# A change to a kernel

A Trainium2 kernel in raw Bass. Each change is traced through the code before it is run; then its result is given, and at the end why.

## The inputs

From the reference program:

~~~python
D_MODEL = 1024
BATCH = 1
SEQ = 1024
DEPTH = 1
CHUNK = 64
S5_WIDTH = 512
S5_GROUP = 16
S5_GROUPS = S5_WIDTH // S5_GROUP
S5_STATE = 64
CONV_WIDTH = 512
CONV_K = 3
ATTN_HEADS = 8
HEAD_DIM = 64
ATTN_WIDTH = ATTN_HEADS * HEAD_DIM
Q_BLOCK = 128
N_BRANCH = 3
MIX_WIDTH = S5_WIDTH + CONV_WIDTH + ATTN_WIDTH
D_FF = 4 * D_MODEL
IN_WIDTH = S5_WIDTH + 3 * CONV_WIDTH + 3 * ATTN_WIDTH + ATTN_HEADS + N_BRANCH * D_MODEL
EPS = 1e-6
NEG_INF = -1e30
N_HEADS = 4
MIX_W = N_HEADS * HEAD_DIM
N_BRANCH_2 = 4
ATT_LEFT_CHUNKS = 8
ATT_BAND = (ATT_LEFT_CHUNKS + 1) * CHUNK
REL_MAX = 256
REL_SIZE = REL_MAX + CHUNK
NEG_BIG = -1e30
HG_BLOCK = 16
LOG_FLOOR = 1e-30
GM_BLOCK = 128
GM_GROUPS = N_HEADS
GM_GROUP_W = MIX_W // GM_GROUPS
CONV_W = 4
LRU_C = 8.0
FFN_HIDDEN = ((8 * D_MODEL // 3 + 255) // 256) * 256
IN_SIZES = [MIX_W] * 11 + [N_BRANCH_2 * D_MODEL]
IN_COLS = sum(IN_SIZES)
_first_inputs = second_inputs
_narrow_inputs = second_inputs
def setup_inputs(seed=0):
    out = dict(first_inputs(seed))
    for name, value in second_inputs(seed + 1).items():
        if name != "x":
            out[name + "_2"] = value
    return out
def setup_inputs(seed=0):
    import zlib
    import numpy as np
    out = dict(_drawn_inputs(seed))
    spreads = {}
    factors = {'b_gate': 8.0,
     's5_a_re': 8.0,
     's5_b_re': 3.307,
     's5_b_im': 3.329,
     's5_c_re': 3.293,
     's5_c_im': 3.295}
    for name, (base, spread) in spreads.items():
        noise = np.random.default_rng([zlib.crc32(name.encode()), seed]).standard_normal(out[name].shape)
        drawn = base * np.exp(spread * noise) if base else spread * noise
        out[name] = __import__('jax').numpy.asarray(drawn.astype(out[name].dtype))
    for name, factor in factors.items():
        out[name] = (out[name] * factor).astype(out[name].dtype)
    return out
~~~

## The kernel

This version passes the check below. Parts that the changes do not touch are left out, as marked.

~~~python
import math
from contextlib import ExitStack, contextmanager
import numpy as np
import concourse.bass as bass
from concourse import mybir
from concourse.alu_op_type import AluOpType as ALU
P = 128
L = 1024
D = 1024
KT = D // P
HALF = 512
HD = 64
EPS = 1e-6
S5_G, S5_P, S5_H = 32, 64, 16
PAIRS = S5_G // 2
T = 8
CH = L // T
FOX_HEADS = 8
FF1 = 4096
# ... lines 20 to 22 left out
HID2 = 2816
# ... lines 24 to 33 left out
AQ, AK, AV, BQ, BF, BI, BG, CU, CV, DX, DG, GATE2 = 0, 2, 4, 6, 8, 10, 12, 14, 16, 18, 20, 22
# ... lines 35 to 46 left out
class Lane:
    def __init__(self, engine, sem, start):
        self.engine, self.sem = engine, sem
        self.n = start
        self.here = self.per = 0
        self.unit = 1
        COUNTERS.append(self)
        engine.sem_inc(sem, start)
    def after(self, *marks):
        for m in marks:
            if m is not None:
                self.engine.wait_ge(m[0], m[1])
        return self.engine
    def then(self, *marks):
        return self.after((self.sem, self.n), *marks)
    def mark(self, instruction):
        instruction.then_inc(self.sem, self.unit)
        self.n = self.n + self.unit
        self.here += self.unit
        return (self.sem, self.n)
    def last(self):
        return (self.sem, self.n)
    def turn_ago(self, mark):
        return (self.sem, mark[1] - self.per)
class Count(Lane):
    def __init__(self, sem, unit=16):
        self.sem, self.unit = sem, unit
        COUNTERS.append(self)
        self.n = self.here = self.per = 0
@contextmanager
def loop(nc, turns, per):
    start = {c: c.n for c in per}
    fixed = {c: c.n for c in COUNTERS if c not in per}
    with nc.Fori(0, turns) as i:
# ... lines 81 to 83 left out
        assert all(c.here == per[c] for c in per), [(c.sem.name, c.here) for c in per]
        assert all(c.n is fixed[c] for c in fixed), [c.sem.name for c in fixed if c.n is not fixed[c]]
    for c in per:
        c.n, c.per = start[c] + turns * per[c], 0
# ... lines 88 to 91 left out
def _build(nc, ctx, t, out):
    def sb(at, name, shape, dt=F32, line=LINE):
        fill = -(-(-nc.sbuf_base // 32) * 32) % line // 4
        if 4 * math.prod(shape[1:]) >= line and fill:
            at.enter_context(nc.sbuf_tensor(name + "_fill", [P, fill], F32))
        return at.enter_context(nc.sbuf_tensor(name, shape, dt))
    def sem(name):
        return ctx.enter_context(nc.semaphore(name))
    def scratch(name, shape):
        return nc.dram_tensor(name, shape, F32, kind="Internal").ap()
    proj1, proj2 = scratch("proj1", (N1, P, L)), scratch("proj2", (N2, P, L))
# ... lines 103 to 108 stand in the diff
    V = Lane(nc.vector, sem("vector"), 1024)
    A = Lane(nc.scalar, sem("scalar"), 1024)
    G = Lane(nc.gpsimd, sem("gpsimd"), 1024)
    PE = Lane(nc.tensor, sem("tensor"), 1024)
    load = Count(sem("load"))
    store = Count(sem("store"))
    loads = [Count(sem(f"load{n}")) for n in range(2)]
    stores = [Count(sem(f"store{n}")) for n in range(2)]
    outs = [Count(sem(f"out{n}")) for n in range(2)]
    x_in_sem = [Count(sem(f"x_in{n}")) for n in range(KT)]
    u_in = [Count(sem(f"u_in{n}")) for n in range(4)]
    s5_in = Count(sem("s5_in"))
    dl_in = Count(sem("dl_in"))
    lru_in = Count(sem("lru_in"))
    hg_in = [Count(sem(f"hg_in{n}")) for n in range(2)]
    glu_in = [Count(sem(f"glu_in{n}")) for n in range(2)]
    qk_in = Count(sem("qk_in"))
# ... lines 126 to 131 stand in the diff
        def __init__(self, tiles, n_tiles, points):
            self.tiles, self.n_tiles, self.points = tiles, n_tiles, points
            self.done = self.passed = 0
            self.base, self.ahead, self.aim = 0, 0.0, n_tiles
        def __enter__(self):
            background.append(self)
            return self
        def point(self, n):
# ... lines 140 to 175 left out
    raw = sb(ctx, "w_raw", [P, 2, KT * P])
    whi = sb(ctx, "w_hi", [P, 2, KT * P], F32R)
    wlo = sb(ctx, "w_lo", [P, 2, KT * P], F32R)
    pair = [ctx.enter_context(nc.psum_tensor(f"pair{i}", [P, L], F32)) for i in range(2)]
    wide = ctx.enter_context(nc.psum_tensor("wide", [P, L], F32))
    bank = [ctx.enter_context(nc.psum_tensor(f"bank{i}", [P, HALF], F32)) for i in (6, 7)]
    act_hi = sb(ctx, "act_hi", [P, KT, L], F32R)
    act_lo = sb(ctx, "act_lo", [P, KT, L], F32R)
    rs = sb(ctx, "rs", [P, L])
    def col(name, i):
        at = VEC[name][0]
        return vec[:, at + i:at + i + 1]
    vec_ready = load.mark(SP.dma_start(vec[:], t["vec"]))
    G.mark(G.then().memset(ident[:], 0.0))
    G.mark(G.then().affine_select(out=ident[:], in_=ident[:], compare_op=ALU.not_equal, fill=1.0, base=0,
                                  pattern=[[-1, P]], channel_multiplier=1))
    G.mark(G.then().memset(causal[:], 0.0))
    G.mark(G.then().affine_select(out=causal[:], in_=causal[:], compare_op=ALU.is_ge, fill=-1e30, base=0,
                                  pattern=[[-1, P]], channel_multiplier=1))
    ones_ready = G.mark(G.then().memset(ones[:], 1.0))
    s_raw = [sem("raw0"), sem("raw1")]
    s_whi = sem("whi")
    s_split = sem("split")
    s_mm = sem("mm")
    for s, e in ((s_whi, nc.scalar), (s_split, nc.gpsimd), (s_mm, nc.tensor)):
        e.sem_inc(s, 2)
    used = {"units": 0, "blocks": 0}
    def split_unit(b, slot, fills, pieces=1):
        nc.scalar.wait_ge(s_raw[slot], 16 * fills)
        nc.scalar.wait_ge(s_mm, b + 1)
        nc.scalar.copy(whi[:, slot, :], raw[:, slot, :]).then_inc(s_whi, 1)
        nc.gpsimd.wait_ge(s_whi, b + 3)
        n = KT * P // pieces
        for at in range(0, KT * P, n):
            last = nc.gpsimd.tensor_tensor(wlo[:, slot, at:at + n], raw[:, slot, at:at + n],
                                           whi[:, slot, at:at + n].bitcast(F32), ALU.subtract)
        last.then_inc(s_split, 1)
    def fetch_unit(b, slot):
        if not (isinstance(b, int) and b < 2):
            SP.wait_ge(s_split, b + 1)
        SP.dma_start(raw[:, slot, :], t["stream"][b]).then_inc(s_raw[slot], 16)
    for n in range(2):
        fetch_unit(n, n)
# ... lines 219 to 225 stand in the diff
            reads, out_pair = pair_read[at], pair[at]
            for k in range(tiles):
                n = o * tiles + k if packed else 8 * o + k
# ... lines 229 to 237 stand in the diff
                hi, lo = rhs(o, k)
                w_hi, w_lo = (x[:, slot, w * P:(w + 1) * P] for x in (whi, wlo))
                for n_pass, (wt, a) in enumerate(((w_hi, hi), (w_hi, lo), (w_lo, hi))):
                    for h in range(2):
                        last = nc.tensor.matmul(out_pair[:, h * HALF:(h + 1) * HALF], wt, a[:, h * HALF:(h + 1) * HALF],
                                                start=k == 0 and n_pass == 0, stop=k == tiles - 1 and n_pass == 2)
                if w == 7 or (not packed and k == tiles - 1):
                    last.then_inc(s_mm, 1)
                    ready = (s_mm, b + 3)
                elif k == tiles - 1:
                    ready = PE.mark(last)
                if ahead and (w == 7 or (not packed and k == tiles - 1)):
                    split_unit(b + 2, slot, i * (per_turn // 2) + ((base + n // 8 + 2) // 2 + 1))
                yield
            evict(i, o, out_pair, ready, reads.mark)
    def stage(turns, per_turn, n_out, tiles, rhs, evict, per=None, ahead=False):
        if ahead:
            b = used["units"] + 1
            split_unit(b, b % 2, b // 2 + 1)
        if turns == 1:
            for _ in products(0, used["units"], per_turn, n_out, tiles, rhs, evict):
                pass
        else:
            assert per_turn % 2 == 0 and n_out % 2 == 0
            per = dict(per or {})
            per.update({c: n_out // 2 for c in pair_read})
            with loop(nc, turns, per) as i:
                for _ in products(i, used["units"], per_turn, n_out, tiles, rhs, evict, ahead):
                    pass
        advance(turns * per_turn, turns * n_out)
    def advance(units, blocks):
        used["units"] += units
        used["blocks"] += blocks
    pair_read = [Count(sem(f"pair_read{n}"), 1) for n in range(2)]
    for c in pair_read:
        nc.vector.sem_inc(c.sem, 1)
        c.n = 1
    def act_rhs(o, k):
# ... lines 276 to 291 left out
    def spread_inv_sqrt(rstd, scale, mark, g=1, rows=False, between=None):
# ... lines 293 to 315 left out
    class TwoBlocks:
        def __init__(self, tiles, rhs, split=False, final=False, called=False):
# ... lines 318 to 322 left out
        def tile(self, o, h, k):
            b = self.base + o
            slot, half = b % 2, slice(h * HALF, (h + 1) * HALF)
# ... lines 326 to 332 left out
            if k == 0 and h == 0:
                nc.tensor.wait_ge(s_split, b + 3)
                nc.tensor.wait_ge(reads.sem, reads.n)
            hi, lo = self.rhs(o, k)
            w_hi, w_lo = (x[:, slot, k * P:(k + 1) * P] for x in (whi, wlo))
# ... lines 338 to 340 left out
            if k == self.tiles - 1:
                if h == 0:
                    self.ready[o, h] = PE.mark(last)
                else:
                    last.then_inc(s_mm, 1)
# ... lines 346 to 365 left out
    def half_root(n, ps, scale, mark, rows=None):
# ... lines 367 to 383 left out
    def bridge(tail, tail_evict, y, squares, x, x_ready, sq, gain, out_dram, next_gain, head=None, head_evict=None,
               last_square=None):
        halves = [slice(h * HALF, (h + 1) * HALF) for h in range(2)]
        sides = [wide[:, half] for half in halves]
# ... lines 388 to 391 left out
        summed = G.last()
# ... lines 393 to 403 left out
        added, split, done = {}, {}, {0: [], 1: []}
# ... lines 405 to 423 left out
        def step(h, k):
# ... lines 425 to 434 left out
            free = (done[h][k - 2],) if k > 1 else (done[0][-1], summed) if h else ()
# ... lines 436 to 443 left out
        for k in range(KT):
            step(0, k)
            if k == (1 if next_gain else 0):
# ... lines 447 to 449 left out
                summed = G.last()
            if k == 2:
                half_sums(bank[1][:], squares[:, halves[1]], True, False, summed)
                sums = half_sums(bank[1][:], last_square[0], False, True, last_square[1])
# ... lines 454 to 484 left out
    def square_sum(y, sq, squares, mark):
        a = A.mark(A.after(mark, G.last()).activation(sq, y, ACT.Square))
        G.mark(G.after(a).tensor_tensor(squares, squares, sq, ALU.add))
    def to_dram(dst, row, buf, n=2):
        def evict(i, o, psum, ready, read):
            slot = o % 2
            stored = outs[slot].last()
            done = read(V.after(ready, stored).tensor_tensor(buf[:, slot, :], psum[:], rs[:], ALU.mult))
            SP.wait_ge(*done)
            outs[slot].mark(SP.dma_start(dst[i * n + (row + o)], buf[:, slot, :]))
# ... lines 495 to 506 left out
    def transposes(dst, src, n, width, src_mark, rows=P, free=None, between=None, after=None):
        done = free
# ... lines 509 to 525 left out
    def short_conv(at, stored):
# ... lines 527 to 529 left out
        def fetch(i):
            for row in (X_, B_, C_):
                SP.wait_ge(*stored[row + i])
            if i:
                SP.wait_ge(*convolved[i - 1])
                SP.wait_ge(*stores[1].last())
# ... lines 536 to 560 left out
    def attention(heads, tiles, src, rows, stored, mixed, row0, head_bias, add_bias, name, beside, first_queue=nc.sync):
        entered, settled = [x.last() for x in (V, A, G, PE, load, store, *loads)], [x.last() for x in stores]
        for engine in (nc.vector, nc.scalar, nc.gpsimd, nc.sync):
            for m in entered:
                engine.wait_ge(*m)
        NT = L // P
        halves = src.rearrange("b (h p) n -> (b h) p n", h=2)
        with ExitStack() as at:
# ... lines 569 to 577 left out
            def fetch(h):
# ... lines 579 to 581 left out
                for n in range(3):
                    queue.wait_ge(*stored[rows[n] + h // 2])
# ... lines 584 to 718 left out
        loaded, diagonal, read, parts = {}, {}, {}, []
# ... lines 720 to 754 left out
    def s5(first_two, first_evicts, w, stored):
        RE, IM = 0, 1
        with ExitStack() as keep:
# ... lines 758 to 848 left out
            with ExitStack() as at:
# ... lines 850 to 863 left out
                for k in range(KT):
                    g = col("g_pre_mix", k)
                    a = A.mark(A.after(arrived[k]).activation(act_hi[:, k, :], x[:, k, :], ACT.Copy, scale=g))
                    split = V.mark(V.after(a).scalar_tensor_tensor(act_lo[:, k, :], x[:, k, :], g,
# ... lines 868 to 931 left out
            def chunks(n):
                SP.wait_ge(*stored[U_ + n])
# ... lines 934 to 1064 left out
            SP.wait_ge(*stored[F_])
# ... lines 1066 to 1183 left out
    def hgrn(constants, stored):
        NT = L // P
        masks, reset, heads, lb = constants
        band_read, band_out = [V.last(), A.last(), PE.last(), *(s.last() for s in bias_load)], stores[0].last()
        with ExitStack() as at:
# ... lines 1189 to 1195 left out
            for engine in (nc.vector, nc.scalar, nc.gpsimd, SP):
                for s, n in band_read:
                    engine.wait_ge(s, n)
# ... lines 1199 to 1205 left out
            def fetch(i):
                if i:
                    SP.wait_ge(*band_out)
                for buf, row in zip((f, *sets[i][0:4]), (BF, BQ, BI, BG)):
                    SP.wait_ge(*stored[row + i])
# ... lines 1211 to 1363 left out
            for i in range(2):
                q, vi, g, kf, b = sets[i]
                values_in = transposes(vt[:, i, :, :], lambda j: vi[:, j * P:(j + 1) * P], NT, P, gated,
                                       free=bank_read[1][0], after=lambda: point(2))
# ... lines 1368 to 1370 left out
                if i == 0:
                    sigmoids, gated = silus(1)
# ... lines 1373 to 1379 left out
    def gmlp_lru(ops, stored, freed):
        for engine in (nc.vector, nc.scalar, nc.gpsimd, SP):
            for s, n in freed:
                engine.wait_ge(s, n)
        for row in range(CU, GATE2):
            SP.wait_ge(*stored[row])
# ... lines 1386 to 1391 left out
    def gmlp(at, ops, x):
        NT = L // P
# ... lines 1394 to 1396 left out
        sq = vt[:].rearrange("p k n m -> p k (n m)")
# ... lines 1398 to 1413 left out
        for k in range(2):
            a = A.mark(A.then().activation(sq[:, k, :], v[:, k, :], ACT.Square))
            sums = row_sums(sq[:, k, :], k, 2, a)
# ... lines 1417 to 1424 left out
        for k in range(2):
            vt_ready = transposes(vt[:, k, :, :], lambda j, k=k: v[:, k, j * P:(j + 1) * P], NT, P, n,
                                  free=vt_ready or sums, after=lambda: point(1))
# ... lines 1428 to 1449 left out
        for mark in freed:
# ... lines 1451 to 1462 left out
        convolved, read = [], None
# ... lines 1464 to 1482 left out
        for fn, dst in ((ACT.Tanh, la), (ACT.Exp, r)):
# ... lines 1484 to 1507 left out
    class Operands:
        def __init__(self, at, n_in, name):
            self.hi, self.lo = (sb(at, name + n, [P, n_in, L], F32R) for n in "hl")
            self.arrived, self.ready = {}, {}
        def load(self, n, row, *marks, into=None):
            for m in marks:
                SP.wait_ge(*m)
            dst = self.lo[:, n, :] if into is None else self.hi[:, into, :]
            self.arrived[n] = mixed_in[n].mark(SP.dma_start(dst.bitcast(F32), row))
        def split_turned(self, n, at):
            src = self.hi[:, at, :].bitcast(F32).rearrange("p (j m) -> p m j", j=T)
            hi, lo = (x[:, n, :].rearrange("p (m j) -> p m j", j=T) for x in (self.hi, self.lo))
            a = A.mark(A.after(self.arrived[n]).copy(hi, src))
            self.ready[n] = V.mark(V.after(a).tensor_tensor(lo, src, hi.bitcast(F32), ALU.subtract))
        def split(self, first, end):
            for n in range(first, end):
                hi, lo = self.hi[:, n, :], self.lo[:, n, :]
# ... lines 1525 to 1530 left out
    def merge(ops, proj, gate_row, branches, gate_bias, gates, sums, parts, stored, rows_stored, late_splits):
        tiles = 12 // branches if branches == 3 else 2
        n_out = KT * branches
# ... lines 1534 to 1548 left out
        def evict(i, o, psum, ready, read):
            block, br = o // branches, o % branches
            part, g, m = parts[br % 2], gates[br], sums[block % len(sums)]
            if o == 0:
                V.after(*rows_stored())
            if br == 0:
                done = read(V.then(ready, opened[o]).tensor_tensor(m, g, psum[:], ALU.mult))
            else:
                free = (G.sem, G.n - (branches == 4 and br > 1))
                done = read(V.then(ready, opened[o], free).tensor_tensor(part, g, psum[:], ALU.mult))
                if br < branches - 1:
                    G.mark(G.then(done).tensor_tensor(m, m, part, ALU.add))
                else:
                    V.mark(V.after(done, G.last()).tensor_tensor(m, m, part, ALU.add))
            if block < KT - 1:
                fetch_gate(o + branches, done, *(rows_stored() if o == 0 else ()))
            if o + 1 < n_out:
                open_gate(o + 1)
            if br == branches - 1:
                high[block] = A.mark(A.after(V.last()).copy(act_hi[:, block, :], m))
            later = len(sums) > 1
            if br == (0 if later else branches - 1) and block >= later or o == n_out - 1 and later:
                b = block - (later and br == 0)
                V.mark(V.after(high[b]).tensor_tensor(act_lo[:, b, :], sums[b % len(sums)], act_hi[:, b, :].bitcast(F32),
                                                      ALU.subtract))
            if o in late_splits:
                ops.split(*late_splits[o])
        for o in range(branches):
            fetch_gate(o, *stored[o])
        yield
        open_gate(0)
        stage(1, n_out * tiles // 8, n_out, tiles, rhs, evict)
        barrier()
        yield
    mixed_in = [Count(sem(f"mixed_in{n}")) for n in range(12)]
# ... lines 1584 to 1592 stand in the diff
        y, sq, squares = late.y, late.sq, late.squares
        G.mark(G.then().memset(squares[:], 0.0))
        merged = V.last()
        nc.tensor.wait_ge(V.sem, V.n - 2)
        x_ready = [x_in_sem[k].mark(SP.dma_start(late.hl[:, k, :].bitcast(F32), x_dram[k])) for k in range(KT)]
        def rhs(o, k):
            if o == 0 and k == KT - 1:
                PE.after(merged)
            return act_rhs(o, k)
        def evict(i, o, psum, ready, read):
            dst = y[:, bass.ds(i * 2 + o, 1), :].rearrange("p a n -> p (a n)")
            square_sum(dst, sq[:], squares[:], read(V.after(ready).tensor_copy(dst, psum[:])))
        def tail_evict(o, half, psum, ready, read):
            dst = y[:, 6 + o, half]
            a = read(A.after(ready).copy(dst, psum))
            if o and half.start:
                last_of(last_square, dst, sq[:, half], a)
            else:
                square_sum(dst, sq[:, half], squares[:, half], a)
        stage(3, 2, 2, KT, rhs, evict, per={A: 2, G: 2}, ahead=True)
# ... lines 1613 to 1679 stand in the diff
                if o and half.start:
# ... lines 1681 to 1695 stand in the diff
               late.square_row, gain, out_dram, next_gain,
               TwoBlocks(KT, act_rhs, called=True) if next_gain else None, head_evict, last_square)
    def first_rows(dst, row, buf):
        def evict(o, half, psum, ready, read):
            v = read(V.after(ready).tensor_tensor(buf[:, o, half], psum, rs[:, half], ALU.mult))
            if half.start:
                SP.wait_ge(*v)
                outs[o].mark(SP.dma_start(dst[row + o], buf[:, o, :]))
        return evict
    x_in = t["x"]
    PE.after(ones_ready)
    with ExitStack() as at:
# ... lines 1708 to 1712 left out
        stored = {}
        def evict(i, o, psum, ready, read):
            row = rows[o]
            if U_ <= row < U_ + 4:
                evict_u(row - U_, o % 2, psum, ready, read)
            else:
                to_dram(proj1, row - o, buf)(i, o, psum, ready, read)
            stored[row] = outs[o % 2].last()
# ... lines 1721 to 1746 left out
        with Woven(products(0, used["units"], n, n, KT, act_rhs, evict), n * KT, 1) as w:
# ... lines 1748 to 1761 left out
            w.upto(w.done + KT)
            merging = merge(ops, proj1, GATE1, 3, "b_gate", gates, [buf[:, 1, :]], [rs[:], rs[:]],
                            [(stored[GATE1 + 8 * br], outs[0].last()) for br in range(3)],
                            lambda: [s.last() for s in outs], {0: (8, 12)})
            next(merging)
            ops.split(4, 8)
        advance(n, n)
        next(merging)
# ... lines 1770 to 1777 stand in the diff
        stored = {row: outs[row - AQ].last() for row in (AQ, AQ + 1)}
        rows = [AK, AV, AK + 1, AV + 1, *range(BQ, N2)]
        def evict(i, o, psum, ready, read):
            to_dram(proj2, rows[o] - o, buf)(i, o, psum, ready, read)
            stored[rows[o]] = outs[o % 2].last()
        with Woven(products(0, used["units"], 52, 52, KT, act_rhs, evict), 52 * KT, 1) as w:
            with ExitStack() as early:
                hgrn_const, constants_beside = hgrn_constants(early)
# ... lines 1786 to 1790 left out
            ops = Operands(at, 8, "m2")
            w.again(78)
            gmlp_lru(ops, stored, freed)
            gates2, sum2 = sb(at, "m2g", [P, 4, L]), sb(at, "m2s", [P, L])
            merging = merge(ops, proj2, GATE2, 4, None, [gates2[:, n, :] for n in range(4)], [buf[:, 0, :], sum2[:]], [rs[:], buf[:, 1, :]],
                            [(V.last(), A.last()), (), (), [s.last() for s in outs]], lambda: [s.last() for s in outs], {})
            next(merging)
        advance(52, 52)
# ... lines 1799 to 1806 stand in the diff
def _tiles(w):
    k, n = w.shape
    return w.reshape(k // P, P, n // P, P).transpose(2, 0, 1, 3)
def _units(tiles):
    n = tiles.shape[0] // 8
    return tiles.reshape(n, 8, P, P).transpose(0, 2, 1, 3).reshape(n, P, 8 * P)
def _stream(x):
    w_in = x["w_in"][0]
    n_f = F_ * P
    f = np.pad(w_in[:, n_f:n_f + FOX_HEADS], ((0, 0), (0, P - FOX_HEADS)))
    w = _tiles(w_in[:, :n_f])
    conv = [w[row + n:row + n + 1] for n in range(4) for row in (X_, B_, C_)]
    parts = [_tiles(f), w[U_:U_ + 1], w[U_ + 2:X_], w[Q_:F_], *conv, _tiles(w_in[:, n_f + FOX_HEADS:])]
# ... lines 1820 to 1827 stand in the diff
    parts.append(_tiles(x["w_out_2"][0]))
# ... lines 1829 to 1837 stand in the diff
    def cols(v):
        return v.reshape(-1, P).T
    pairs = lambda v: v.reshape(PAIRS, P).T
    v = {
        "g_pre_mix": cols(x["g_pre_mix"]), "g_post_mix": cols(x["g_post_mix"]), "g_pre_mlp": cols(x["g_pre_mlp"]),
        "g_post_mlp": cols(x["g_post_mlp"]), "b_gate": cols(x["b_gate"]), "conv_w": cols(x["conv_w"]),
        "a_re": pairs(x["s5_a_re"]), "a_im": pairs(x["s5_a_im"]),
        "log_dt": np.repeat(x["s5_log_dt"].reshape(PAIRS, 2).T, S5_P, axis=0),
# ... lines 1846 to 1852 left out
    def diagonal(blocks, n):
        m, k, _ = blocks.shape
# ... lines 1855 to 1889 left out
~~~

## The check

Each version is built for the chip and then run in the instruction-level simulator with its race detector on. The run must end, and the outputs must be finite and agree with the reference within bounds. A version can fail by a data race, a semaphore race, a deadlock, NaN or inf, wrong values, a read of memory that it has not written, or a refusal by the build. The simulator fills memory that was never written with NaN and refuses most reads of bytes that still belong to an earlier tile.

## Change 1, to the kernel above

~~~diff
--- before.py
+++ after.py
@@ -103,6 +103,7 @@
     mixed1 = scratch("mixed1", (12, P, L))
     mixed2 = scratch("mixed2", (8, P, L))
     x0, x1, x2, x3 = (scratch(n, (KT, P, L)) for n in ("x0", "x1", "x2", "x3"))
+    hidden1, hidden2 = scratch("hidden1", (FF1 // P, P, L)), scratch("hidden2", (HID2 // P, P, L))
     fox_cum = scratch("fox_cum", (FOX_HEADS, L))
     fox_log = scratch("fox_log", (P, L * FOX_HEADS // P))
     s5_u = scratch("s5_u", (4 * P, T, CH))
@@ -126,6 +127,8 @@
     v_in = Count(sem("v_in"))
     x0_out = Count(sem("x0_out"))
     bias_load = [Count(sem(f"bias{n}")) for n in range(2)]
+    hid_out = [Count(sem(f"hid_out{n}")) for n in range(2)]
+    hid_in = [[Count(sem(f"hid_in{m}{n}")) for n in range(KT)] for m in range(2)]
     SP = nc.sync
     background = []
     class Woven:
@@ -219,7 +222,7 @@
     def first_split():
         split_unit(0, 0, 1)
         fetch_unit(2, 0)
-    def products(i, base, per_turn, n_out, tiles, rhs, evict, ahead=False):
+    def products(i, base, per_turn, n_out, tiles, rhs, evict, ahead=False, own=None):
         packed = n_out * tiles == 8 * per_turn
         for o in range(n_out):
             at = (used["blocks"] + o) % 2
@@ -229,9 +232,10 @@
                 w, slot = n % 8, (base + n // 8) % 2
                 b = i * per_turn + (base + n // 8)
                 if w == 0:
-                    if not ahead:
+                    if not ahead and (own is None or n // 8 + 1 < own):
                         split_unit(b + 1, 1 - slot, i * (per_turn // 2) + ((base + n // 8 + 1) // 2 + 1))
-                    fetch_unit(b + 3, 1 - slot)
+                    if own is None or n // 8 + 1 < own:
+                        fetch_unit(b + 3, 1 - slot)
                     nc.tensor.wait_ge(s_split, b + 3)
                 if k == 0:
                     nc.tensor.wait_ge(reads.sem, reads.n)
@@ -1584,9 +1588,11 @@
     gate_in = [Count(sem(f"gate_in{n}")) for n in range(4)]
     class Late:
         def __init__(self, at, name):
-            self.y, self.sq, self.squares = (sb(at, name + n, w) for n, w in (("y", [P, KT, L]), ("q", [P, L]), ("ss", [P, L])))
+            self.sq, self.squares = (sb(at, name + n, [P, L]) for n in ("q", "ss"))
             self.hh, self.hl = sb(at, name + "hh", [P, 8, L], F32R), sb(at, name + "hl", [P, 8, L], F32R)
             self.x = sb(at, name + "v", [P, 2, L])
+            self.name, self.top = name, at.enter_context(ExitStack())
+            self.y = sb(self.top, name + "y", [P, KT, L])
         def square_row(self, h, n):
             return (self.x[:, 0, 0:HALF], self.x[:, 0, HALF:L], self.sq[:, 0:HALF])[h + n]
     def mix_out(late, x_dram, gain, out_dram, next_gain, head_evict):
@@ -1613,67 +1619,252 @@
         last_square = []
         bridge(TwoBlocks(KT, act_rhs, split=True), tail_evict, y, squares, lambda k: late.hl[:, k, :].bitcast(F32), x_ready,
                late.square_row, gain, out_dram, next_gain, TwoBlocks(KT, act_rhs, called=True), head_evict, last_square)
-    def first_hidden(late, gated):
-        hh, hl, x = late.hh, late.hl, late.x
-        def done(hi, lo, src, mark):
-            a = A.mark(A.after(mark, *free).copy(hi, src))
-            V.mark(V.after(a, *free).tensor_tensor(lo, src, hi.bitcast(F32), ALU.subtract))
+    def hidden_out(late, hidden, o, index, mark):
+        SP.wait_ge(*mark)
+        return hid_out[o].mark(SP.dma_start(hidden[index], late.x[:, o, :]))
+    def first_hidden(late, hidden, gated):
+        x = late.x
         def relu2(o, half, psum, ready, read):
-            a = read(V.then(ready).tensor_tensor(x[:, o, half], psum, rs[:, half], ALU.mult))
-            v = V.mark(V.after(a).scalar_tensor_tensor(x[:, o, half], x[:, o, half], 0.0, x[:, o, half],
-                                                       ALU.max, ALU.mult))
-            done(hh[:, o, half], hl[:, o, half], x[:, o, half], v)
+            v = read(V.after(ready).scalar_tensor_tensor(x[:, o, half], psum, 0.0, rs[:, half], ALU.max, ALU.mult))
+            a = A.mark(A.after(v).activation(x[:, o, half], x[:, o, half], ACT.Square))
+            if half.start:
+                hidden_out(late, hidden, o, o, a)
         def swiglu(o, half, psum, ready, read):
-            v = read(V.then(ready).tensor_tensor(x[:, o, half], psum, rs[:, half], ALU.mult))
+            v = read(V.after(ready).tensor_tensor(x[:, o, half], psum, rs[:, half], ALU.mult))
             if o == 0:
                 A.mark(A.after(v).activation(x[:, 0, half], x[:, 0, half], ACT.Silu))
             else:
-                v = V.mark(V.after(v, A.last()).tensor_tensor(x[:, 1, half], x[:, 0, half], x[:, 1, half], ALU.mult))
-                done(hh[:, 0, half], hl[:, 0, half], x[:, 1, half], v)
-        free = ()
+                v = V.mark(V.then(A.last()).tensor_tensor(x[:, 1, half], x[:, 0, half], x[:, 1, half], ALU.mult))
+                if half.start:
+                    hidden_out(late, hidden, 1, 0, v)
         return swiglu if gated else relu2
-    def mlp(late, x_dram, gain, out_dram, next_gain, groups, gated, head_evict=None):
-        acc, sq, squares, hh, hl, x = late.y, late.sq, late.squares, late.hh, late.hl, late.x
+    def mlp(late, x_dram, gain, out_dram, next_gain, act_gain, hidden, groups, gated, head_evict=None):
+        sq, squares, hh, hl, x, y = late.sq, late.squares, late.hh, late.hl, late.x, late.y
+        H0, H1 = slice(0, HALF), slice(HALF, L)
+        pairs_in_all = sum(groups) if gated else sum(groups) // 2
+        pairs = pairs_in_all - 2
+        base = used["units"]
         V.after(*(s.last() for s in stores))
-        G.mark(G.after(PE.last()).memset(squares[:], 0.0))
-        def hidden_done(index, s, mark):
-            hi, lo = (h[:, bass.ds(index, 1), :].rearrange("p a n -> p (a n)") for h in (hh, hl))
-            a = A.mark(A.after(mark).copy(hi, x[:, s, :]))
-            V.mark(V.after(a).tensor_tensor(lo, x[:, s, :], hi.bitcast(F32), ALU.subtract))
+        A.after(*(s.last() for s in stores))
+        stored = {}
         def evict_relu2(i, o, psum, ready, read):
-            s = o % 2
-            a = read(V.then(ready).tensor_tensor(x[:, s, :], psum[:], rs[:], ALU.mult))
-            v = V.mark(V.after(a).scalar_tensor_tensor(x[:, s, :], x[:, s, :], 0.0, x[:, s, :],
-                                                       ALU.max, ALU.mult))
-            hidden_done(i * 2 + o, s, v)
+            v = read(V.after(ready, hid_out[o].last()).scalar_tensor_tensor(x[:, o, :], psum[:], 0.0, rs[:],
+                                                                            ALU.max, ALU.mult))
+            a = A.mark(A.after(v).activation(x[:, o, :], x[:, o, :], ACT.Square))
+            hidden_out(late, hidden, o, 2 + o, a)
         def evict_swiglu(i, o, psum, ready, read):
-            v = read(V.then(ready).tensor_tensor(x[:, o, :], psum[:], rs[:], ALU.mult))
+            v = read(V.after(ready, hid_out[1].last()).tensor_tensor(x[:, o, :], psum[:], rs[:], ALU.mult))
             if o == 0:
                 A.mark(A.after(v).activation(x[:, 0, :], x[:, 0, :], ACT.Silu))
             else:
-                v = V.mark(V.after(v, A.last()).tensor_tensor(x[:, 1, :], x[:, 0, :], x[:, 1, :], ALU.mult))
-                hidden_done(i, 1, v)
-        for n, tiles in enumerate(groups):
-            turns, hidden = (tiles, evict_swiglu) if gated else (tiles // 2, evict_relu2)
-            per = {A: 2, V: 2 if gated else 4}
-            final = n == len(groups) - 1
-            if n == 0:
-                stage(turns - 1, 2, 2, KT, act_rhs, lambda i, *a: hidden(i + 1, *a), per=per)
+                v = V.mark(V.then(A.last()).tensor_tensor(x[:, 1, :], x[:, 0, :], x[:, 1, :], ALU.mult))
+                hidden_out(late, hidden, 1, 1, v)
+        T2, T1, T4, T3 = range(4)
+        def t_tile(of, i, k):
+            return of[:, 2 * i + k // 2, k % 2 * HALF:(k % 2 + 1) * HALF]
+        b_ready = {}
+        def token_sums_of(k):
+            g0, g1 = col(act_gain, k), col(act_gain, k + 4)
+            y0, y1 = y[:, k, :], y[:, k + 4, :]
+            b12 = A.mark(A.after(V.last()).activation(y0[:, H1], y0[:, H1], ACT.Copy, scale=g0))
+            v3 = V.mark(V.after(b12).scalar_tensor_tensor(y1[:, H1], y1[:, H1], g1, y0[:, H1], ALU.mult, ALU.subtract))
+            v1 = V.mark(V.then().scalar_tensor_tensor(y0[:, H1], y0[:, H0], g0, y0[:, H1], ALU.mult, ALU.subtract))
+            v2 = V.mark(V.then().scalar_tensor_tensor(y0[:, H0], y0[:, H0], g0, y1[:, H1], ALU.mult, ALU.add))
+            v4 = V.mark(V.then().scalar_tensor_tensor(y1[:, H0], y1[:, H0], g1, y0[:, H0], ALU.mult, ALU.subtract))
+            src = {T1: (y0[:, H1], v1), T2: (y0[:, H0], v2), T3: (y1[:, H1], v3), T4: (y1[:, H0], v4)}
+            for i in (T3, T1, T2, T4):
+                a = A.mark(A.after(src[i][1]).copy(t_tile(hh, i, k), src[i][0]))
+                engine = V if i == T1 else G
+                e = nc.vector if i == T1 else nc.gpsimd
+                engine.after(a)
+                b_ready[i, k] = engine.mark(e.tensor_tensor(t_tile(hl, i, k), src[i][0],
+                                                            t_tile(hh, i, k).bitcast(F32), ALU.subtract))
+        second = products(0, base, 2, 2, KT, act_rhs, evict_swiglu if gated else evict_relu2, own=2)
+        next(second)
+        for k in range(2):
+            token_sums_of(k)
+        for _ in range(KT):
+            next(second)
+        for k in range(2, 4):
+            token_sums_of(k)
+        for _ in second:
+            pass
+        advance(2, 2)
+        summed = [V.last(), A.last(), G.last()]
+        late.top.close()
+        ring_at, more = ExitStack(), late.name
+        ring_hi, ring_lo = (sb(ring_at, more + n, [P, 3, HALF], F32R) for n in ("rh", "rl"))
+        t1, t2, tv, tw = (sb(ring_at, more + n, [P, HALF]) for n in ("t1", "t2", "tv", "tw"))
+        S1, S2, S3, S4 = sq[:, H0], sq[:, H1], squares[:, H0], squares[:, H1]
+        def ring(j):
+            if j < 4:
+                return (w[:, j // 2, j % 2 * HALF:(j % 2 + 1) * HALF] for w in (whi, wlo))
+            return (w[:, j - 4, :] for w in (ring_hi, ring_lo))
+        first = used["units"]
+        done, weights, sums, read_at = {}, {}, {}, {}
+        def weights_of(q, j):
+            u = first + 2 * q
+            r0, r1 = raw[:, u % 2, :], raw[:, (u + 1) % 2, :]
+            hi, lo = ring(j)
+            src = (r0[:, H0], S2, S1, r1[:, H1], r0[:, H1], S3, S4)[j]
+            if j == 0:
+                for n in range(2):
+                    nc.gpsimd.wait_ge(s_raw[(u + n) % 2], 16 * ((u + n) // 2 + 1))
+                    nc.scalar.wait_ge(s_raw[(u + n) % 2], 16 * ((u + n) // 2 + 1))
+                sums[q, 2] = G.mark(G.then().tensor_tensor(S1, r1[:, H0], r1[:, H1], ALU.add))
+                sums[q, 1] = G.mark(G.then().tensor_tensor(S2, S1, r0[:, H0], ALU.subtract))
+            elif j == 1:
+                sums[q, 5] = G.mark(G.then().tensor_tensor(S3, r0[:, H0], r1[:, H0], ALU.subtract))
+            elif j == 2:
+                sums[q, 6] = G.mark(G.then().tensor_tensor(S4, S2, r0[:, H1], ALU.subtract))
+            if q:
+                free = (done[q - 1, j],)
             else:
-                stage(turns, 2, 2, KT, act_rhs, hidden, per=per)
-            hidden_last = V.last()
-            nc.tensor.wait_ge(V.sem, V.n - 2)
+                free = ((s_mm, first + (1 if j < 2 else 2)),) if j < 4 else summed
+            a = A.mark(A.after(sums.get((q, j)), *free).copy(hi, src))
+            weights[q, j] = G.mark(G.after(a).tensor_tensor(lo, src, hi.bitcast(F32), ALU.subtract))
+            if j == 4:
+                G.then()
+                nc.gpsimd.sem_inc(s_split, 2)
+                nc.scalar.sem_inc(s_whi, 2)
+                for n in range(2):
+                    fetch_unit(u + 2 + n, (u + n) % 2)
+        b_hi = (lambda k: act_hi[:, k, H0], lambda k: t_tile(hh, T2, k), lambda k: t_tile(hh, T1, k),
+                lambda k: t_tile(hh, T4, k), lambda k: act_hi[:, k + 4, H0], lambda k: t_tile(hh, T3, k),
+                lambda k: act_hi[:, k + 4, H1])
+        b_lo = (lambda k: act_lo[:, k, H0], lambda k: t_tile(hl, T2, k), lambda k: t_tile(hl, T1, k),
+                lambda k: t_tile(hl, T4, k), lambda k: act_lo[:, k + 4, H0], lambda k: t_tile(hl, T3, k),
+                lambda k: act_lo[:, k + 4, H1])
+        t_of = {1: T2, 2: T1, 3: T4, 5: T3}
+        sides = [pair[at][:, half] for at in range(2) for half in (H0, H1)]
+        bank_of = (0, 1, 2, 3, 0, 1, 2)
+        def product(q, j):
+            hi, lo = ring(j)
+            out = sides[bank_of[j]]
+            if q == 0 and j == 0:
+                for c in pair_read:
+                    nc.tensor.wait_ge(c.sem, c.n)
+            PE.after(weights[q, j], read_at.get((q, j - 4) if j > 3 else (q - 1, j if j == 3 else j + 4)))
+            for k in range(4):
+                if q == 0 and j in t_of:
+                    PE.after(b_ready[t_of[j], k])
+                w_hi, w_lo = (w[:, k * P:(k + 1) * P] for w in (hi, lo))
+                for n_pass, (wt, a) in enumerate(((w_hi, b_hi[j](k)), (w_hi, b_lo[j](k)), (w_lo, b_hi[j](k)))):
+                    last = nc.tensor.matmul(out, wt, a, start=k == 0 and n_pass == 0 and j < 4,
+                                            stop=k == 3 and n_pass == 2, skip_group_check=True)
+            if j < 5:
+                done[q, j] = PE.mark(last)
+            else:
+                last.then_inc(s_mm, 1)
+                done[q, j] = (s_mm, first + 2 * q + j - 2)
+        def combined(q, j):
+            a, b, c, d = sides
+            ready = done[q, j]
+            if j == 0:
+                read_at[q, 0] = V.mark(V.after(ready).tensor_copy(t1[:], a))
+            elif j == 1:
+                read_at[q, 1] = V.mark(V.then(ready).tensor_tensor(t2[:], t1[:], b, ALU.add))
+            elif j == 2:
+                read_at[q, 2] = V.mark(V.after(ready).tensor_tensor(tw[:], t1[:], c, ALU.subtract))
+            elif j == 3:
+                read_at[q, 3] = V.mark(V.after(ready).tensor_tensor(tv[:], t1[:], d, ALU.add))
+            elif gated:
+                gated_out(q, j, ready)
+            else:
+                relu2_out(q, j, ready)
+        def relu2_out(q, j, ready):
+            a, b, c, d = sides
+            if j == 4:
+                read_at[q, 4] = V.mark(V.after(ready, hid_out[0].last()).scalar_tensor_tensor(
+                    x[:, 0, H0], a, 0.0, rs[:, H0], ALU.max, ALU.mult))
+            elif j == 5:
+                V.mark(V.then(ready, hid_out[1].last()).tensor_tensor(x[:, 1, H0], tv[:], b, ALU.add))
+                read_at[q, 5] = V.mark(nc.vector.tensor_tensor(x[:, 1, H1], tw[:], b, ALU.add))
+                v = V.mark(V.then().scalar_tensor_tensor(x[:, 1, :], x[:, 1, :], 0.0, rs[:], ALU.max, ALU.mult))
+                s = A.mark(A.after(v).activation(x[:, 1, :], x[:, 1, :], ACT.Square))
+                stored[2 * q + 5] = hidden_out(late, hidden, 1, 2 * q + 5, s)
+            else:
+                read_at[q, 6] = V.mark(V.after(ready).tensor_tensor(x[:, 0, H1], t2[:], c, ALU.subtract))
+                v = V.mark(V.then().scalar_tensor_tensor(x[:, 0, H1], x[:, 0, H1], 0.0, rs[:, H1], ALU.max, ALU.mult))
+                s = A.mark(A.after(v).activation(x[:, 0, :], x[:, 0, :], ACT.Square))
+                stored[2 * q + 4] = hidden_out(late, hidden, 0, 2 * q + 4, s)
+        def gated_out(q, j, ready):
+            a, b, c, d = sides
+            if j == 4:
+                read_at[q, 4] = V.mark(V.then(ready).tensor_tensor(x[:, 0, H0], a, rs[:, H0], ALU.mult))
+            elif j == 5:
+                V.mark(V.then(ready, hid_out[1].last()).tensor_tensor(x[:, 1, H0], tv[:], b, ALU.add))
+                read_at[q, 5] = V.mark(nc.vector.tensor_tensor(x[:, 1, H1], tw[:], b, ALU.add))
+                V.mark(V.then().tensor_tensor(x[:, 1, :], x[:, 1, :], rs[:], ALU.mult))
+            else:
+                read_at[q, 6] = V.mark(V.after(ready).tensor_tensor(x[:, 0, H1], t2[:], c, ALU.subtract))
+                v = V.mark(V.then().tensor_tensor(x[:, 0, H1], x[:, 0, H1], rs[:, H1], ALU.mult))
+                s = A.mark(A.after(v).activation(x[:, 0, :], x[:, 0, :], ACT.Silu))
+                v = V.mark(V.then(s).tensor_tensor(x[:, 1, :], x[:, 0, :], x[:, 1, :], ALU.mult))
+                stored[q + 2] = hidden_out(late, hidden, 1, q + 2, v)
+        G.after(PE.last())
+        for j in range(7):
+            weights_of(0, j)
+        for q in range(pairs):
+            for j in range(7):
+                product(q, j)
+                combined(q, j)
+                if q + 1 < pairs:
+                    weights_of(q + 1, j)
+        advance(2 * pairs, 2 * pairs)
+        nc.tensor.wait_ge(*read_at[pairs - 1, 6])
+        e = used["units"]
+        split_unit(e, e % 2, e // 2 + 1)
+        fetch_unit(e + 2, e % 2)
+        ring_at.close()
+        acc = sb(late.top, late.name + "acc", [P, KT, L])
+        n_groups = len(groups)
+        first_tile = [sum(groups[:g]) for g in range(n_groups)]
+        last = pairs - 1
+        def home(g):
+            return (hh, hl) if (n_groups - 1 - g) % 2 == 0 else (act_hi, act_lo)
+        here, hidden_ready, group_done = {}, {}, {}
+        def load_hidden(g, k):
+            hi, lo = home(g)
+            n = first_tile[g] + k
+            if g > 1:
+                SP.wait_ge(*group_done[g - 2])
+            elif hi is act_hi:
+                SP.wait_ge(*done[last, 0 if k < 4 else 6])
+            else:
+                SP.wait_ge(*done[last, (1, 2, 3, 5)[k // 2]])
+            SP.wait_ge(*(hid_out[1 if gated else n % 2].last() if n not in stored else stored[n]))
+            here[g, k] = hid_in[g % 2][k].mark(SP.dma_start(lo[:, k, :].bitcast(F32), hidden[n]))
+        def split_hidden(g, k):
+            hi, lo = home(g)
+            a = A.mark(A.after(here[g, k]).copy(hi[:, k, :], lo[:, k, :].bitcast(F32)))
+            hidden_ready[g, k] = V.mark(V.after(a).tensor_tensor(lo[:, k, :], lo[:, k, :].bitcast(F32),
+                                                                 hi[:, k, :].bitcast(F32), ALU.subtract))
+        for k in range(groups[0]):
+            load_hidden(0, k)
+        for k in range(groups[0]):
+            split_hidden(0, k)
+        A.after(*(s.last() for s in hid_out))
+        G.mark(G.after(V.last()).memset(squares[:], 0.0))
+        for g, tiles in enumerate(groups):
+            final = g == n_groups - 1
+            hi, lo = home(g)
             if final:
                 SP.wait_ge(s_mm, used["units"] + 2)
                 x_ready = [x_in_sem[k].mark(SP.dma_start(act_lo[:, k, :].bitcast(F32), x_dram[k])) for k in range(KT)]
-            def evict(i, o, psum, ready, read, n=n, final=final):
+            else:
+                for k in range(groups[g + 1]):
+                    load_hidden(g + 1, k)
+            def evict(i, o, psum, ready, read, g=g, final=final):
                 dst = acc[:, bass.ds(i * 2 + o, 1), :].rearrange("p a n -> p (a n)")
-                if n == 0:
-                    done = read(V.after(ready).tensor_copy(dst, psum[:]))
+                if g == 0:
+                    done_ = read(V.after(ready).tensor_copy(dst, psum[:]))
                 else:
-                    done = read(V.after(ready).tensor_tensor(dst, dst, psum[:], ALU.add))
+                    done_ = read(V.after(ready).tensor_tensor(dst, dst, psum[:], ALU.add))
                 if final:
-                    square_sum(dst, sq[:], squares[:], done)
+                    square_sum(dst, sq[:], squares[:], done_)
+                elif o < groups[g + 1]:
+                    split_hidden(g + 1, o)
             def tail_evict(o, half, psum, ready, read):
                 dst = acc[:, 6 + o, half]
                 v = read(V.after(ready).tensor_tensor(dst, dst, psum, ALU.add))
@@ -1681,15 +1872,15 @@
                     last_of(last_square, dst, sq[:, half], v)
                 else:
                     square_sum(dst, sq[:, half], squares[:, half], v)
-            def hidden_rhs(o, k, last=hidden_last, tiles=tiles):
-                if o == 0 and k == tiles - 1:
-                    PE.after(last)
-                return hh[:, k, :], hl[:, k, :]
-            stage(3 if final else 4, 2, 2, tiles, hidden_rhs, evict, per={A: 2, G: 2} if final else None,
-                  ahead=final)
-            if not final:
-                for e in (nc.scalar, nc.vector):
-                    e.wait_ge(s_mm, used["units"] + 2)
+            def hidden_rhs(o, k, g=g, hi=hi, lo=lo):
+                if o == 0:
+                    PE.after(hidden_ready[g, k])
+                return hi[:, k, :], lo[:, k, :]
+            if final:
+                stage(3, 2, 2, tiles, hidden_rhs, evict, per={A: 2, G: 2}, ahead=True)
+            else:
+                stage(1, 8, 8, tiles, hidden_rhs, evict)
+                group_done[g] = (s_mm, used["units"] + 2)
         last_square = []
         tail = TwoBlocks(tiles, hidden_rhs, split=True, final=not next_gain)
         bridge(tail, tail_evict, acc, squares, lambda k: act_lo[:, k, :].bitcast(F32), x_ready,
@@ -1770,8 +1961,9 @@
     with ExitStack() as at:
         late = Late(at, "f1")
         SP.wait_ge(*x0_out.last())
-        mix_out(late, x0, "g_post_mix", x1, "g_pre_mlp", first_hidden(late, False))
-        mlp(late, x1, "g_post_mlp", x2, "norm_mix_pre", (8, 8, 8, 8), False, first_rows(proj2, AQ, late.x))
+        mix_out(late, x0, "g_post_mix", x1, "g_pre_mlp", first_hidden(late, hidden1, False))
+        mlp(late, x1, "g_post_mlp", x2, "norm_mix_pre", "g_pre_mlp", hidden1, (8, 8, 8, 8), False,
+            first_rows(proj2, AQ, late.x))
         barrier()
     with ExitStack() as at:
         buf = sb(at, "p2", [P, 2, L])
@@ -1799,8 +1991,8 @@
         next(merging)
     with ExitStack() as at:
         late = Late(at, "f2")
-        mix_out(late, x2, "norm_mix_post", x3, "norm_ffn_pre", first_hidden(late, True))
-        mlp(late, x3, "norm_ffn_post", out, None, (8, 8, 6), True)
+        mix_out(late, x2, "norm_mix_post", x3, "norm_ffn_pre", first_hidden(late, hidden2, True))
+        mlp(late, x3, "norm_ffn_post", out, None, "norm_ffn_pre", hidden2, (8, 8, 6), True)
     for s, n in ((0, (used["units"] + 2) // 2), (1, (used["units"] + 1) // 2)):
         SP.wait_ge(s_raw[s], 16 * n)
     barrier()
@@ -1820,8 +2012,7 @@
     wb = _tiles(x["w_branch"][0])
     parts += [wb, _tiles(x["w_out"][0])]
     w1, w2 = _tiles(x["w_ff1"][0]), _tiles(x["w_ff2"][0])
-    for g in range(4):
-        parts += [w1[8 * g:8 * g + 8], w2[:, 8 * g:8 * g + 8]]
+    parts += [w1, *(w2[:, 8 * g:8 * g + 8] for g in range(4))]
     w = _tiles(x["w_in_2"][0])
     parts += [w[:AK], *(w[row + n:row + n + 1] for n in range(2) for row in (AK, AV)), w[BQ:]]
     parts.append(_tiles(x["w_branch_2"][0].reshape(D, D)))
@@ -1829,9 +2020,10 @@
     w1, w2 = _tiles(x["w_ffn_in_2"][0]), _tiles(x["w_ffn_out_2"][0])
     n = HID2 // P
     w1 = np.stack([w1[:n], w1[n:]], 1)
+    parts.append(w1)
     for g in (0, 8, 16):
         m = min(8, n - g)
-        parts += [w1[g:g + m], np.pad(w2[:, g:g + m], ((0, 0), (0, 8 - m), (0, 0), (0, 0)))]
+        parts.append(np.pad(w2[:, g:g + m], ((0, 0), (0, 8 - m), (0, 0), (0, 0))))
     tiles = np.concatenate([p.reshape(-1, P, P) for p in parts] + [np.zeros((8, P, P), np.float32)])
     return _units(tiles)
 def _lay_out(x):
~~~

### Trace

1. Hunks in order.
- Adds DRAM scratch `hidden1` (32 rows) and `hidden2` (22 rows).
- Adds `hid_out` (2 semaphores) and `hid_in` (16).
- `products` takes `own`, which stops prefetch splits and fetches.
- `Late` puts `y` last, in its own stack `top`.
- `first_hidden` and `mlp` are rewritten: hidden tiles go to DRAM, and the remaining up-projection runs in pairs of units with seven half-size products over the four banks of `pair`. `ring_hi`, `ring_lo`, `t1`, `t2`, `tv`, `tw` take the place of `y`, then `acc` does.
- The down-projection becomes `stage(1, 8, 8, ...)`, with the last group looped.
- Two call sites change, and `_stream` is reordered.

2. Algebra. With A from `r0`, `r1` and B from the activations: `v3` gives B22-B12 (T3), `v1` gives B11-B12 (-T1), `v2` gives B11+T3 (T2), `v4` gives B21-T2 (-T4). S1=A21+A22, S2=S1-A11, S3=A11-A21, and `S4` holds S2-A12.
- The products are P1=A11B11, S2T2, -S1T1, -A22T4, A12B21, S3T3 and -(A12-S2)B22.
- Bank a becomes P1+A12B21, which is C11. `tv`+b is P1-A22T4+S2T2+S3T3, which is C21. `tw`+b is C22. `t2`-c is P1+S2T2+S1T1+(A12-S2)B22, which is C12.
- All four quadrants match.

3. PSUM. Products 0 to 3 start banks 0 to 3; 4, 5, 6 use `start` false on banks 0, 1, 2. The Trainium skill's PSUM page says a write without the first flag adds where the bit is set. Product 0 covered the same 512 columns, so product 4 adds. Does the reader collide? Product 4 waits `read_at[q, 0]`, and 5 and 6 wait 1 and 2. The next pair's 0, 1, 2 wait 4, 5, 6, and 3 waits 3. Every re-entry to a bank waits for its last V read.

4. Raw slots and counts. Within `second`, n//8=0 splits b+1 and fetches b+3; n//8=1 does neither. With `first`=base+2, units first and first+1 are then in `raw`, and `s_split` is first+2.
- At j=4, `G.then()` precedes `sem_inc(s_split, 2)`, giving first+4; the fetches of first+2 and first+3 wait first+3 and first+4. All reads of `raw` are finished by then, since each G subtraction waited for A's copy; j=5 and 6 read only S3 and S4.
- `s_mm` gains one at j=5 and one at j=6: first+2q+3 and first+2q+4, as `done` records.
- At the end e=first+2*pairs and `s_split`=e+2; `split_unit(e)` raises it to e+3, exactly what `fetch_unit(e + 2)` asks. Unit e+1 was already fetched by the last pair.

5. Old weights in `whi` at q=0. For j<2 (slot 0) A waits `s_mm >= first + 1`, meaning unit first-2 is finished. Does slot 0 belong to that unit? Only if `first` is even. The printed stream before `w_ff1` gives, if `X_` is `U_ + 4` and F_=28, 1+1+2+12+12+24=52 units, then 12 for `w_branch` and 8 for `w_out`: 72. The head takes 72 and 73, base is 74 and `first` is 76, even. Between the two MLPs there are 32+32+54+8+8=134 units, again even. The constants are in omitted lines, and row `U_ + 1` is absent from the printed list. A 53rd unit would make `first` odd and the wait one unit short. As printed, the count supports the wait; this remains a risk.

6. Ring reuse. `weights_of(q+1, j)` waits `done[q, j]`, and G's `lo` write follows A's copy. S1 and S2 are rewritten under `G.then`, after the G subtraction that itself waited for A's read. These hold.

7. `t1`, `t2`, `tv`, `tw`. V.then at j=1 covers the `t1` copy, so the plain `V.after` at j=2 and 3 reads a finished `t1`. V.then at j=5 covers `tv`, `tw`, `t2`; the second add, bare `nc.vector`, writes the other half of `x[:, 1]` and sits behind that same wait. Each V instruction has at most one PSUM input. G has none.

8. `x` and the hidden stores. The relu2 form waits `hid_out[0].last()` at j=4 and `hid_out[1].last()` at j=5 before writing. The gated form waits `hid_out[1]` at j=5; `x[:, 0]` is read only by A and V, and V.then at j=4 orders it. So each store semaphore has one DMA in flight, and its partial counts cannot meet another wait.

9. The head lost `V.then` in `relu2`/`swiglu`. Is `rs` finished? `bridge` is the caller and its `rs` lines are omitted. `first_rows` reads `rs` and writes `late.x` under `V.after(ready)` alone as the same bridge's `head_evict`, so the printed order requirement is identical. The omitted lines set the actual mark.

10. Tokens and space. `t_tile` rows are 2i+k//2, so i=0..3, k=0..3 fill 8 rows by halves. V and A wait for `stores` before `y` is overwritten. After `late.top.close()`, 32 KiB is free; the rings take 12 KiB and the four temporaries 8 KiB. A's first ring write waits `summed`; V's first `t1` write waits a product whose weights follow all G reads of `y`. `acc` then equals the old `y` in size, and `top` is last in the stack.

11. Reloading. With four groups the homes are act, hh, act, hh; with three they are hh, act, hh. So the final group uses `hh`, and `act_lo` is free for x. `load_hidden` waits j=0 or 6 for act rows and (1,2,3,5)[k//2] for hh rows, matching T2, T1, T4, T3 in rows 0-1, 2-3, 4-5, 6-7. For g>1 it waits `group_done[g-2]`. DRAM rows 0 to 3 wait the last store on their semaphore, the rest their own mark. Tile counts: 2+2+28=32 and 1+1+20=22.

12. Down-projection. `nc.tensor.wait_ge(*read_at[pairs - 1, 6])` covers all four banks, because V's marks come in order. 8*8=64=8*8 keeps `packed`. In the final loop `hidden_rhs` waits fixed V marks, and V is not among the loop's counters. The SP queue waits only on earlier work, so no cycle appears.

13. No fault follows from the printed lines. The riskiest new access is A's first copy into `whi` slot 0. It is closed by `(s_mm, first + (1 if j < 2 else 2))` with `first` even. The forecast is a pass, with a data race there as the main alternative.

Verdict before the run: it passes the check (chance of passing: 76 in 100).

### Result

The version failed with a data race.

~~~text
RaceCondition: Single-core race (core 0)
READ(f2v) without proper synchronization with prior op WRITE(f2v) which is DVE instruction #1584, but this READ is only synchronized with DVE instructions through #1583.
Prior Instruction I-22423 : DVE TensorTensor wait:S[tensor]>=1594 out=[dt.float32@f2v_set+1024:[[2048, 128], [1, 512]]] in=[dt.float32@pair1_set:[[1024, 128], [1, 512]], dt.float32@rs_set:[[1024, 128], [1, 512]]] op=AluOpType.mult  update:S[pair_read1]++1
Current Instruction I-22426 : DVE TensorTensor wait:S[scalar]>=1954 out=[dt.float32@f2v_set+1024:[[2048, 128], [1, 512]]] in=[dt.float32@f2v_set:[[2048, 128], [1, 512]], dt.float32@f2v_set+1024:[[2048, 128], [1, 512]]] op=AluOpType.mult  update:S[vector]++1
~~~

## Trying a fix

The message sets a DVE multiply that reads `f2v`, that is `late.x` of the gated block, against the DVE write just before it. The write, I-22423, waits `S[tensor]>=1594`, fills `x[:, 1, 0:HALF]` and updates `S[pair_read1]`. The read, I-22426, waits `S[scalar]>=1954` and is covered only through DVE #1583, one short of #1584. Both are in `swiglu` at `o == 1`. `read` marks a `pair_read` count and does not raise `V.n`, so `V.then(A.last())` asks for earlier vector marks only. The change had replaced `V.after(v, A.last())` by it and so dropped `v`. The repair has to wait for `v` before the in-place product. `evict_swiglu` has the same slip. `gated_out` marks its PSUM reads with `V.mark`, so its `V.then` covers them.

~~~diff
--- before.py
+++ after.py
@@ -1635,5 +1635,5 @@
                 A.mark(A.after(v).activation(x[:, 0, half], x[:, 0, half], ACT.Silu))
             else:
-                v = V.mark(V.then(A.last()).tensor_tensor(x[:, 1, half], x[:, 0, half], x[:, 1, half], ALU.mult))
+                v = V.mark(V.then(v, A.last()).tensor_tensor(x[:, 1, half], x[:, 0, half], x[:, 1, half], ALU.mult))
                 if half.start:
                     hidden_out(late, hidden, 1, 0, v)
@@ -1658,5 +1658,5 @@
                 A.mark(A.after(v).activation(x[:, 0, :], x[:, 0, :], ACT.Silu))
             else:
-                v = V.mark(V.then(A.last()).tensor_tensor(x[:, 1, :], x[:, 0, :], x[:, 1, :], ALU.mult))
+                v = V.mark(V.then(v, A.last()).tensor_tensor(x[:, 1, :], x[:, 0, :], x[:, 1, :], ALU.mult))
                 hidden_out(late, hidden, 1, 1, v)
         T2, T1, T4, T3 = range(4)
~~~

Each product now waits for the `pair_read` mark of the write whose result it reads, and keeps its waits on the vector and scalar marks. The mark belongs to an earlier vector instruction, so no cycle arises, and no count or space total changes. The remaining risk is the rest of the gated block: its seven products, the reload into `hh` and the six-tile last group come after this point and may hide a second fault. The message lies in `f2v`, so the ungated block has likely passed already. Chance of passing: 87 in 100.

The patched version passed the check.

The pass confirms that naming `v` closes the reported race and that the rest of the gated block holds in the check; the patched version was not run on a chip. The patch cures the fault and gives up no part of the change. The `evict_swiglu` hunk was not tested alone. "asks for earlier vector marks only" is inexact: `V.then(A.last())` also waits for the scalar mark. That the ungated block had likely passed rested on the printed order of the two blocks and on the check stopping at the first race it meets, which is not shown.

## Why change 1 failed

The rule is that a VectorE read of a same-engine result needs an explicit drain between the two or a wait on a mark that the producing instruction or a later compute instruction on that engine raises, or on another mark that is ordered after such a one. The message shows the missing wait, and the Trainium skill's VectorE page says that DRAIN does not make a same-engine read-after-write safe. Before the change, `V.after(v, A.last())` gave that wait in both places.

On a chip: the VectorE page says DRAIN does not make a same-engine read-after-write safe, but its measured cases are a `[P,1]` scalar and a tail read. A full 512-column read in the same order is not among them, so harm here is unclear and not run.

The trace in hindsight. Step 9 went wrong. It noticed the lost `V.then` in `relu2`/`swiglu` and then asked only whether `rs` is finished. The other altered wait in `swiglu`, `V.then(A.last())` where the removed line read `V.after(v, A.last())`, was never tested. No step visited the same line in `evict_swiglu`.

The printed code was enough to see it. `Lane.then` waits on `self.n`, which only the lane's own marks advance, and `evict(i, o, out_pair, ready, reads.mark)` in `products` passes a `pair_read` counter's mark as `read` to `evict_swiglu`. The caller of `swiglu` is in left-out lines; there the message shows the same counter.

Step 7 accepted `V.then` correctly for the seven products, because there `read_at` is set by `V.mark`; that distinction was not carried to the two evictions. Step 8's claim about `gated_out` stands for the same reason. Step 13 was false in turn: a fault does follow from the printed lines of `evict_swiglu`, and the data race it named as the alternative was placed at `whi` slot 0 instead. Step 11 is wrong for the gated form, without harm: `stored[q + 2]` holds rows 2 and 3 there, so only rows 0 and 1 wait for the last store on the semaphore. Step 5's parity doubt is not borne out: the patched version keeps `(s_mm, first + (1 if j < 2 else 2))` unchanged and passes.

To carry over. When a change replaces a wait on a named mark by a lane's `then()`, check which semaphore the producer's completion raises: an instruction marked through another counter, such as `read`, is not covered by the lane's own count until a later compute instruction or explicit drain on that engine has raised it.
